# A change to a kernel

A Trainium2 kernel in Tile. Each change is traced through the code before it is run; then its result is given, and at the end why.

## The inputs

From the reference program:

~~~python
D_MODEL = 2048
BATCH = 1
SEQ = 256
DEPTH = 1
HEAD_DIM = 64
BLOCK_Q = 128
SWA_HEADS = 16
SWA_KV_HEADS = 2
SWA_WINDOW = 128
NSA_HEADS = 16
NSA_KV_HEADS = 2
CMP_BLOCK = 32
CMP_STRIDE = 16
CMP_HIDDEN = 256
SEL_BLOCK = 64
SEL_TOPK = 16
SEL_LOCAL = 2
NSA_WINDOW = 512
REL_BUCKETS = 32
REL_MAX_DIST = 4096
REL_HEADS = SWA_HEADS + NSA_HEADS
MEM_LEN = 256
XA_HEADS = 4
XA_HEAD_DIM = 128
D_FF = 4 * D_MODEL
DN_ALPHA = (2.0 * DEPTH) ** 0.25
DN_BETA = (8.0 * DEPTH) ** -0.25
LN_EPS = 1e-5
NEG_INF = -1e30
FORCE_SCORE = 1e4
SPLIT_SIZES = (SWA_HEADS * HEAD_DIM, SWA_KV_HEADS * HEAD_DIM, SWA_KV_HEADS * HEAD_DIM, NSA_HEADS * HEAD_DIM,
               NSA_KV_HEADS * HEAD_DIM, NSA_KV_HEADS * HEAD_DIM, NSA_KV_HEADS * HEAD_DIM,
               NSA_KV_HEADS * HEAD_DIM, NSA_KV_HEADS * HEAD_DIM, NSA_KV_HEADS * HEAD_DIM,
               3 * NSA_HEADS, 2 * D_MODEL)
kernel_name = "hybrid_swa_sink_nsa_gated_deepnorm"
~~~

The reference program's inputs, by name, type and shape:

~~~text
x: float32 [1, 256, 2048]
mem: float32 [1, 256, 2048]
w_in: float32 [1, 2048, 7216]
attn_sinks: float32 [1, 16]
rel_bias_table: float32 [32, 32]
cmp_pos_k: float32 [1, 32, 64]
cmp_w1_k: float32 [1, 2048, 256]
cmp_w2_k: float32 [1, 256, 64]
cmp_pos_v: float32 [1, 32, 64]
cmp_w1_v: float32 [1, 2048, 256]
cmp_w2_v: float32 [1, 256, 64]
w_branch_swa: float32 [1, 1024, 2048]
w_branch_nsa: float32 [1, 1024, 2048]
w_mix_out: float32 [1, 2048, 2048]
ln1_g: float32 [1, 2048]
ln1_b: float32 [1, 2048]
xa_w_q: float32 [1, 2048, 512]
xa_w_kv: float32 [1, 2048, 1024]
xa_w_o: float32 [1, 512, 2048]
ln2_g: float32 [1, 2048]
ln2_b: float32 [1, 2048]
mlp_w1: float32 [1, 2048, 8192]
mlp_w2: float32 [1, 8192, 2048]
ln3_g: float32 [1, 2048]
ln3_b: float32 [1, 2048]
~~~

## The kernel

This version passes the check below. Parts that the changes do not touch are left out, as marked.

~~~python
import math
from contextlib import ExitStack
import numpy as np
import concourse.bass as bass
import concourse.tile as tile
from concourse import mybir
from concourse._compat import with_exitstack
from concourse.masks import make_identity
F32 = mybir.dt.float32
F32R = mybir.dt.float32r
AF = mybir.ActivationFunctionType
OP = mybir.AluOpType
AX = mybir.AxisListType.X
PSUM = bass.MemoryType.PSUM
P = 128
S = 256
D = 2048
KD = D // P
# ... lines 19 to 22 left out
COL_QA, COL_KA, COL_VA, COL_QB = 0, 1024, 1152, 1280
COL_KC, COL_KS = 2304, 2560
COL_GA, COL_GB = 3120, 5168
RAW_BUFS = 5
AHEAD = 3
CMP_AT = 7
CHUNK = 1072
def fp(ap):
    return ap.bitcast(F32)
class Chunk:
    def __init__(self, loads, n, mm, pre=None, with_split=None, post=None, cap=AHEAD, extra=None):
# ... lines 34 to 39 stand in the diff
    def add(self, gen, label):
        self.active.append([gen, label, next(gen)])
    def job(self, gen, label):
        self.jobs.append((gen, label))
    def phase(self, which):
        if which == "pe":
            self.slots += 1
        if which == "pe" and self.jobs and not (self.jobs[0][1] == "nsa" and self.slots % 6 == 0):
            gen, label = self.jobs.pop(0)
            self.add(gen, label)
# ... lines 50 to 56 left out
    def require(self, *labels):
        while any(i[1] in labels for i in self.active) or any(j[1] in labels for j in self.jobs):
            self.phase("ev")
            self.phase("pe")
    def take(self, name):
        while name in self.locks:
            yield "pe"
        self.locks.add(name)
# ... lines 65 to 67 left out
def layer(ctx: ExitStack, tc: tile.TileContext, x, mem, w_in, attn_sinks, rel_bias_table,
          cmp_pos_k, cmp_w1_k, cmp_w2_k, cmp_pos_v, cmp_w1_v, cmp_w2_v, w_branch_swa, w_branch_nsa,
          w_mix_out, ln1_g, ln1_b, xa_w_q, xa_w_kv, xa_w_o, ln2_g, ln2_b, mlp_w1, mlp_w2, ln3_g, ln3_b,
# ... lines 71 to 73 left out
    x, mem, w_in, out = x[0], mem[0], w_in[0], out[0]
    side = Side()
    box = {}
    const = ctx.enter_context(tc.tile_pool(name="const", bufs=1))
    stream = ctx.enter_context(tc.tile_pool(name="stream", bufs=1))
    big = ctx.enter_context(tc.tile_pool(name="big", bufs=1))
    psum = ctx.enter_context(tc.tile_pool(name="psum", bufs=1, space=PSUM))
    def slot(i, shape, dt, name):
        return big.tile(shape, dt, tag=f"T{i}", name=name)
    def bank(tag, name, shape=(P, 512), bufs=None):
        return psum.tile(list(shape), F32, tag=tag, name=name, bufs=bufs or (4 if tag == "acc" else 1))
    idle = const.tile([P, P], F32R, name="idle")
    nc.vector.memset(fp(idle), 0.0)
    def keep_warm(n, tag):
        if n:
            ps = bank(tag, "warm")
# ... lines 90 to 102 left out
    chunks = []
    evac_first = set()
    def two(ap):
        return ap.rearrange("p (a b) -> p a b", a=2)
    state = {"load": 0, "split": 0}
    raws, hs, ls, consumed = {}, {}, {}, set()
    def emit_load():
        c = state["load"]
        raw = stream.tile([P, CHUNK], F32, tag="raw", name="raw", bufs=RAW_BUFS)
        for dst, src in chunks[c].loads:
# ... lines 113 to 163 left out
    def mm_w(acc, xh, xl, h, l, first, last, opens=None, closes=None, cols=None):
# ... lines 165 to 172 left out
    def block_x(w, kt, n0, n, lhs, evac, tags=("acc",) * 4, pre=None, pres=None, with_split=None, rows_last=0, extra=()):
# ... lines 174 to 176 left out
        box = {}
        chunkwise = rows_last < 6
        for k0 in range(0, kt, a_k):
            def mm(h, l, k0=k0):
                if k0 == 0:
                    tiles = [bank(tags[j], "acc") for j in range(2 * nb)]
                    box["acc"] = {(s, b): tiles[s * nb + b][:, :bw] for s in range(2) for b in range(nb)}
                if rows_last and k0 >= kt - rows_last:
                    held = box.setdefault("held", [])
                    held.append((k0, h, l))
                    if chunkwise and k0 < kt - 1:
                        for b in range(nb):
                            mm_rows(held[-1:], 0, b)
                    if k0 == kt - 1:
                        for s in range(2):
                            for b in range(nb):
                                mm_rows(held[-1:] if s == 0 and chunkwise else held, s, b)
                                evac({(s, b): box["acc"][s, b]})
                    return
                for a in range(a_k):
                    k = k0 + a
                    xh, xl = lhs(k)
                    mm_x(box["acc"], lambda s: xh[:, s * P:(s + 1) * P], lambda s: xl[:, s * P:(s + 1) * P],
                         h, l, [(a * n + b * bw, a * n + (b + 1) * bw) for b in range(nb)], k == 0, k == kt - 1)
            def mm_rows(held, s, b):
                a = box["acc"][s, b]
                for k, h, l in held:
# ... lines 204 to 207 left out
                    nc.tensor.matmul(a, lhsT=xl, rhs=h, start=False, stop=k == kt - 1)
            def post():
                evac({(s, b): box["acc"][s, b] for s in range(2) for b in range(nb)})
            if a_k == 1:
                loads = [(lambda r: r[:, :n], row_src(w, k0, n0, n))]
            else:
                loads = [(lambda r: r[:, :1024].rearrange("p (a n) -> p a n", a=a_k),
                          w[k0 * P:(k0 + a_k) * P, n0:n0 + n].rearrange("(a p) n -> p a n", p=P))]
            chunks.append(Chunk(loads, 1024, mm, pre=pres[k0] if pres else pre if k0 == 0 else None,
                                with_split=(lambda k0=k0: with_split(k0, a_k)) if with_split else None,
# ... lines 218 to 223 stand in the diff
        box = {}
        for k0 in range(0, KD, a_k):
            def mm(h, l, k0=k0):
                if k0 == 0:
                    tiles = [bank(tags[j], "acc") for j in range((nt + 1) // 2)]
                    box["t"] = tiles
                    box["acc"] = [tiles[t // 2][:, (t % 2) * S:(t % 2 + 1) * S] for t in range(nt)]
                for a in range(a_k):
                    k = k0 + a
                    xh, xl = rhs(k)
                    mm_w(box["acc"], xh, xl, h[:, a * n:(a + 1) * n], l[:, a * n:(a + 1) * n], k == 0, k == KD - 1)
            def post():
                evac(box["t"])
            if a_k == 1:
                loads = [(lambda r: r[:, :n], row_src(w, k0, n0, n))]
            else:
                loads = [(lambda r: r[:, :1024].rearrange("p (a n) -> p a n", a=a_k),
                          w[k0 * P:(k0 + a_k) * P, n0:n0 + n].rearrange("(a p) n -> p a n", p=P))]
            chunks.append(Chunk(loads, 1024, mm, pre=pre if k0 == 0 else None,
                                post=post if k0 + a_k == KD else None))
    flip = {"n": 0}
    def copy_any(out_, in_, scale=None):
        flip["n"] ^= 1
        if flip["n"]:
            if scale is None:
                nc.scalar.copy(out_, in_)
            else:
                nc.scalar.mul(out_, in_, scale)
        else:
            if scale is None:
                nc.vector.tensor_copy(out_, in_)
            else:
                nc.vector.tensor_scalar(out_, in_, scale, None, op0=OP.mult)
    def hilo(h_ap, l_ap, src, scale=None):
        if scale is None:
            nc.scalar.copy(h_ap, src)
            nc.vector.tensor_sub(l_ap, src, fp(h_ap))
# ... lines 261 to 267 stand in the diff
            ps = bank(tag, "tr")
            for k in range(2):
                for s in range(2):
# ... lines 271 to 285 stand in the diff
    tab = pa.tile([32, 32], F32, name="tab")
    early = slot(3, [P, 4096], F32, "early")
    kraw = early[:, :768].rearrange("p (i s) -> p i s", i=3)
    oneh, umsk, usb = (early[:32, 768 + 384 * i:1152 + 384 * i] for i in range(3))
    posd = [early[:32, 1920 + P * i:2048 + P * i] for i in range(2)]
# ... lines 291 to 294 left out
    post = early[:, 3904:3968].rearrange("p (i c) -> p i c", i=2)
# ... lines 296 to 303 left out
    for i, pos in enumerate((cmp_pos_k, cmp_pos_v)):
# ... lines 305 to 310 left out
    def load_bias(u):
        t = pa.tile([P, 4, S], F32, tag="tbias", name="tbias", bufs=2)
# ... lines 313 to 316 left out
    def small_start():
        for _ in range(4):
            yield "pe"
        yield from side.take("mi")
        ps = bank("mi", "ups")
        nc.tensor.matmul(ps[:32, :384], lhsT=tab, rhs=oneh, start=True, stop=True)
        for i in range(2):
            nc.tensor.transpose(ps[:, 384 + 32 * i:416 + 32 * i], posd[i], ident[:32, :32])
        yield "ev"
        nc.vector.tensor_add(usb, ps[:32, :384], umsk)
        nc.vector.tensor_copy(post, ps[:, 384:448].rearrange("p (i j) -> p i j", i=2))
        side.give("mi")
# ... lines 329 to 339 left out
    blk = slot(2, [P, 2, KD, 32], F32, "blk")
    bst = slot(4, [P, KD, P], F32R, "bst")
# ... lines 342 to 344 left out
    nc.gpsimd.memset(blk, 0.0)
    hid = {}
    kc = pa.tile([P, 2, 2, 16], F32R, name="kc")
    vcs = pa.tile([P, 2, P], F32R, name="vcs")
    bdh = pa.tile([P, 4, P], F32R, name="bdh")
# ... lines 350 to 357 stand in the diff
            return ap.rearrange("p (a n) -> p a n", a=2)
        return [(lambda r: halves(r[:, :1024])[:, :, :P], halves(rows[:, COL_KA:COL_KA + 256])),
                (lambda r: r[:, 128:384], rows[:, COL_KC:COL_KC + 256]),
                (lambda r: halves(r[:, 384:896])[:, :, :P], halves(rows[:, COL_KS:COL_KS + 256])),
                (lambda r: r[:, 944:1072], rows[:, COL_KS + 256:COL_KS + 384]),
                (lambda r: r[:, 768:944], rows[:, COL_KS + 384:COL_KS + 560])]
    cbox = {}
    def stacks():
        for i, (kh, kl, c0) in enumerate(((kah, kal, 0), (ksh, ksl, 0), (ksh, ksl, S))):
            for g in range(2):
                src = kraw[64 * g:64 * g + 64, i, :]
                for half in (g, 1 - g):
                    o = slice(64 * half, 64 * half + 64)
                    nc.scalar.mul(kh[o, g, c0:c0 + S], src, 0.125)
                same = fp(kh[64 * g:64 * g + 64, g, c0:c0 + S])
                for half in (g, 1 - g):
                    o = slice(64 * half, 64 * half + 64)
                    nc.vector.scalar_tensor_tensor(kl[o, g, c0:c0 + S], src, 0.125, same, op0=OP.mult,
                                                   op1=OP.subtract)
                yield "ev"
        nc.vector.tensor_scalar(gt, gt, 1.0, 0.5, op0=OP.add, op1=OP.mult)
    def compress_blocks():
        cps = cbox["c"]
        for i in range(2):
            v = cps[:, i * S:(i + 1) * S].rearrange("p (c j t) -> p t j c", j=8, t=2)
            pv = post[:, i, :].rearrange("p (j t) -> p t j", t=2)
            for g in range(2):
                gr = slice(64 * g, 64 * g + 64)
# ... lines 386 to 410 left out
    def make_c():
        for k in range(KD):
            def mm(h, l, k=k):
                if k == 0:
                    cbox["acc"] = [bank("acc", "acc") for _ in range(4)]
                    cbox["c"] = bank("o", "acc")
                a = cbox["acc"]
                xh, xl = xk(k)
                first, last = k == 0, k == KD - 1
                mm_x({(0, 0): a[0][:, :432], (1, 0): a[1][:, :432]},
                     lambda s: xh[:, s * P:(s + 1) * P], lambda s: xl[:, s * P:(s + 1) * P], h, l, [(512, 944)],
                     first, last)
                outs = [a[2][:, :S], cbox["c"][:, :S], cbox["c"][:, S:], a[2][:, S:], a[3][:, :S]]
                mm_w(outs, xh, xl, h, l, first, last, (0, 1, 4), (2, 3, 4), (0, 128, 256, 384, 944))
            def post():
                a = cbox["acc"]
                evac_c({"x0": a[0][:, :432], "x1": a[1][:, :432], "w0": a[2], "w1": a[3]})
            chunks.append(Chunk(kv_loads(k), 1072, mm, post=post if k == KD - 1 else None))
    def make_cmp():
        def chunk(i, k0):
            def mm(h, l):
                if i == 0 and k0 == 0:
                    hid["ps"] = bank("lg", "hid")
                o = hid["ps"][:, i * S:(i + 1) * S]
                for a in range(4):
                    k = k0 + a
                    for part in (h, l):
                        nc.tensor.matmul(o, lhsT=bst[:, k, :], rhs=part[:, a * S:(a + 1) * S],
                                         start=k == 0 and part is h, stop=k == KD - 1 and part is l)
            w1 = (cmp_w1_k, cmp_w1_v)[i][0]
            return Chunk([(lambda r: r[:, :1024].rearrange("p (a n) -> p a n", a=4),
                           w1[k0 * P:(k0 + 4) * P, :].rearrange("(a p) n -> p a n", p=P))], 1024, mm,
                         pre=lambda: side.require("cblk"),
                         post=(lambda: side.add(compress(), "compress")) if i == 1 and k0 == KD - 4 else None)
        return [chunk(i, k0) for i in range(2) for k0 in range(0, KD, 4)]
    def compress():
# ... lines 447 to 449 left out
        nc.vector.tensor_copy(hs_[:, S:], hid["ps"][:, S:])
        yield "pe"
        yield from side.take("mi")
        ps = [bank("mi", "hidt"), bank("pt", "hidt")]
        for i in range(2):
            r = slice(64 * i, 64 * i + 64)
            for j in range(2):
                nc.tensor.matmul(ps[i][:, 32 * j:32 * j + 32], lhsT=hs_[r, (2 * i + j) * P:(2 * i + j + 1) * P],
                                 rhs=sel[r], start=True, stop=True)
        yield "ev"
        side.give("mi")
        hx, hq = early[:, 2688:2816], early[:, 2816:2944]
        nc.scalar.copy(hx[:, :64], ps[0][:, :64])
        nc.vector.tensor_copy(hx[:, 64:], ps[1][:, :64])
        nc.vector.tensor_mul(hq, hx, hx)
        nc.vector.tensor_scalar(hq, hq, 0.044715, 1.0, op0=OP.mult, op1=OP.add)
        nc.vector.tensor_mul(hq, hq, hx)
        yield "ev"
        nc.scalar.activation(hq, hq, AF.Tanh, scale=GELU_C)
        nc.vector.scalar_tensor_tensor(ht.rearrange("p t c -> p (t c)"), hq[:, :64], 1.0, hx[:, :64], op0=OP.add,
                                       op1=OP.mult)
        nc.vector.scalar_tensor_tensor(hx[:, 64:], hq[:, 64:], 1.0, hx[:, 64:], op0=OP.add, op1=OP.mult)
# ... lines 472 to 474 left out
        yield from side.take("mi")
        ps = bank("mi", "kvc")
        for t in range(2):
            nc.tensor.matmul(ps[:, :32], lhsT=w2k[:, t, :], rhs=ht[:, t, :], start=t == 0, stop=t == 1)
        for g in range(2):
            for t in range(2):
                nc.tensor.matmul(ps[:, 64 + 64 * g:128 + 64 * g],
                                 lhsT=hr[:, t, g].rearrange("p h c -> p (h c)"), rhs=w2v[:, t, :],
                                 start=t == 0, stop=t == 1)
        yield "ev"
# ... lines 485 to 495 stand in the diff
                if (e == 0 and b % 2 == 0) or qs is qs_b:
                    yield "ev"
                src = raw[64 * e:64 * e + 64, 2 * b:2 * b + 2, :]
                h_ap = qs[64 * e:64 * e + 64, 4 * b + e:4 * b + e + 3:2, :]
                l_ap = qs[64 * (1 - e):64 * (1 - e) + 64, 4 * b + e:4 * b + e + 3:2, :]
                nc.scalar.copy(h_ap, src)
                (nc.gpsimd if e else nc.vector).tensor_sub(l_ap, src, fp(h_ap))
    qs_a = qs_b = None
    yt = {}
    class Unit:
        pass
    def unit(u):
        n = Unit()
        n.u, n.nsa, n.g, n.h0 = u, u >= 4, (u % 4) // 2, 4 * (u % 4)
        n.qs = qs_b if n.nsa else qs_a
        n.o = {}
        return n
    def o_bank(n, s):
        n.o[s] = bank(("mi", "o")[s], "o")
        return n.o[s]
    def softmax_job(n, s, qk, regions, order, pv, gate=None, sink=None, first=False, stop=False, done=False, last=False):
        yield "pe"
        lg = bank("lg", "lg")
        for c, w, h, rh, rl in qk:
            o = lg[:, c:c + w]
            if len(rh.shape) == 3:
                o = two(o)
# ... lines 523 to 527 left out
        st = pa.tile([P, 4, 4], F32, tag="st", name="st", bufs=6)
# ... lines 529 to 538 left out
        nc.vector.tensor_scalar(nm, mx, -1.0, None, op0=OP.mult)
# ... lines 540 to 542 left out
        for i, (c, w, h) in enumerate(regions):
# ... lines 544 to 550 left out
        if gate is not None:
            smv = two(sm) if len(gate.shape) == 3 else sm
# ... lines 553 to 556 left out
        pt = bank("pt", "pt")
        for i, b in enumerate(order):
            nc.tensor.transpose(pt[:, i * P:(i + 1) * P], p[:, b * P:(b + 1) * P], ident)
        yield "ev"
        pth = pa.tile([P, 512], F32R, tag="pth", name="pth", bufs=2)
        ptl = pa.tile([P, 512], F32R, tag="ptl", name="ptl", bufs=2)
        hilo(pth, ptl, pt)
        yield "pe"
        o = o_bank(n, s) if first else n.o[s]
        for i, (c, w, v, oc) in enumerate(pv):
            nc.tensor.matmul(o[:, oc:oc + w], lhsT=v, rhs=pth[:, c:c + w], start=first and i == 0, stop=False)
            nc.tensor.matmul(o[:, oc:oc + w], lhsT=v, rhs=ptl[:, c:c + w], start=False, stop=stop and i == len(pv) - 1)
        if done:
# ... lines 570 to 576 stand in the diff
            nc.scalar.copy(yl, o[64:128, :])
            yield "ev0"
            for e in range(2):
                a, b = (t.rearrange("p (k e q) -> p e k q", k=2, e=2)[:, e] for t in (o[0:64, :], yl))
                nc.vector.tensor_add(y[64 * e:64 * e + 64], a, b)
            yield "ev0"
            k0 = 2 * (n.u % 4)
            th, tl = yt[name]
            hilo(th[:, k0:k0 + 2, s * P:(s + 1) * P], tl[:, k0:k0 + 2, s * P:(s + 1) * P], y)
    def swa_unit(u):
        n = unit(u)
        g = n.g
        for hp in range(2):
            hh = (2 * hp, 2 * hp + 1)
            side.job(softmax_job(
                n, 1, [(i * S, S, h, kah[:, g, :], kal[:, g, :]) for i, h in enumerate(hh)],
                [(i * S, S, h) for i, h in enumerate(hh)], (0, 2, 1, 3),
# ... lines 594 to 599 left out
    def cmp_job(n):
        yield "pe"
        g = n.g
        lg = bank("lg", "lgc")
# ... lines 604 to 608 left out
        p = pa.tile([P, 2, 4, 32], F32, tag="pc", name="pc", bufs=2)
# ... lines 610 to 631 left out
        pt = bank("pt", "ptc")
# ... lines 633 to 636 left out
        nc.scalar.copy(ptt[:, :S], pt[:, :S])
        for s in (1, 0):
            yield "ev0"
            for h in range(4):
                r = slice(32 * h, 32 * h + 32)
                hilo(bdh[r, h, :], bdl[r, h, :], ptt[r, s * P:(s + 1) * P])
            yield "pe"
            o = o_bank(n, s)
            for part in (bdh, bdl):
                nc.tensor.matmul(o, lhsT=vcs[:, g, :], rhs=part.rearrange("p h q -> p (h q)"), start=part is bdh,
                                 stop=False)
    def nsa_unit(u):
        n = unit(u)
        g = n.g
        side.job(cmp_job(n), "nsa")
        for b in range(2):
            for hp in range(2):
                hh = (2 * hp, 2 * hp + 1)
                cols = slice(b * S, b * S + S)
                side.job(softmax_job(
                    n, 1, [(i * S, S, h, ksh[:, g, cols], ksl[:, g, cols]) for i, h in enumerate(hh)],
                    [(i * S, S, h) for i, h in enumerate(hh)], (0, 2, 1, 3),
                    [(t * S, S, vs[:, t, 1 + b, g, :], hp * S) for t in range(2)],
                    gate=gt[:, 1].rearrange("p (h j) -> p j h", j=3)[:, 1 + b, n.h0 + 2 * hp:n.h0 + 2 * hp + 2],
                    stop=b == 1 and hp == 1, done=b == 1 and hp == 1), "nsa")
        def rk(t):
            return two(t[:, g, :])[:, :, :P]
        for hp in range(2):
            hh = (2 * hp, 2 * hp + 1)
            side.job(softmax_job(
                n, 0, [(i * S, S, h, rk(ksh), rk(ksl)) for i, h in enumerate(hh)],
                [((2 * i + b) * P, P, h) for i, h in enumerate(hh) for b in range(2)], (0, 2, 1, 3),
                [(b * S, S, vs[:, 0, 1 + b, g, :], hp * S) for b in range(2)],
# ... lines 670 to 676 stand in the diff
            yield from stack_q(qs_a, raw)
            for u in range(4):
# ... lines 679 to 685 stand in the diff
            yield from stack_q(qs_b, raw)
            yield "ev"
            for u in range(4, 8):
# ... lines 689 to 698 stand in the diff
        return box["m"]
    def evac_ga(n0):
        def evac(acc):
            m = merged()
            for (s, b), a in acc.items():
                c = n0 + 512 * b
                nc.scalar.activation(m[:, s, c:c + 512], a, AF.Tanh, scale=0.5)
        return evac
    def evac_ba(n0):
        def evac(acc):
            m = merged()
            for (s, b), a in acc.items():
                c = n0 + 512 * b
                nc.vector.scalar_tensor_tensor(m[:, s, c:c + 512], m[:, s, c:c + 512], 1.0, a, op0=OP.add, op1=OP.mult)
        return evac
    def load_rows(dst, src):
        for c in range(0, D, 512):
            yield "ev"
            nc.sync.dma_start(out=dst[:, :, c:c + 512], in_=src[:, c:c + 512].rearrange("(s p) n -> p s n", p=P))
    def swap_pools():
        side.require("swa", "nsa", "stacks")
        pa_cm.__exit__(None, None, None)
        box["pbcm"] = tc.tile_pool(name="pb", bufs=1, reuse_waits="tile")
        pb = box["pb"] = box["pbcm"].__enter__()
        box["memraw"] = pb.tile([P, 2, D], F32, tag="memraw", name="memraw")
        side.add(load_rows(box["memraw"], mem), "memload")
    def evac_gb(n0):
        def evac(acc):
            for (s, b), a in acc.items():
                t = box["tb", s, b] = box["pb"].tile([P, 512], F32, tag="xptt", name="tb", bufs=4)
                nc.scalar.activation(t, a, AF.Tanh, scale=0.5)
        return evac
    def evac_bb(n0):
        def evac(acc):
            m = merged()
            for (s, b), a in acc.items():
                c = n0 + 512 * b
                t = box["pb"].tile([P, 512], F32, tag="xp", name="gtmp", bufs=3)
# ... lines 737 to 748 stand in the diff
        return lambda k: (yt[name][0][:, k, :], yt[name][1][:, k, :])
    for n0 in (0, 1024):
        block_x(w_in, KD, COL_GA + n0, 1024, xk, evac_ga(n0))
        block_x(w_branch_swa[0], 8, n0, 1024, yk("a"), evac_ba(n0), pre=lambda: side.require("swa"))
        if n0:
            evac_first.add(len(chunks) - 1)
    for n0 in (0, 1024):
# ... lines 756 to 761 stand in the diff
        side.require("mt0")
        pb = box["pb"]
        box["res"] = slot(0, [P, 2, D], F32, "res")
        side.add(load_rows(box["res"], x), "xload")
        box["kt"] = pb.tile([P, 4, S], F32, name="kt")
        box["v"] = pb.tile([P, 2, 512], F32, name="v")
        box["qt"] = pb.tile([P, 4, S], F32, name="qt")
        box["oth"] = pb.tile([P, 4, S], F32R, name="oth")
        box["otl"] = pb.tile([P, 4, S], F32R, name="otl")
        def memt():
# ... lines 772 to 781 stand in the diff
            r = box["res"]
            for (s, b), a in acc.items():
                c = n0 + 512 * b
                nc.vector.scalar_tensor_tensor(r[:, s, c:c + 512], r[:, s, c:c + 512], scale, a, op0=OP.mult,
                                               op1=OP.add)
            if between:
                between(s, c // 512)
            for (s, b), a in acc.items():
                c = n0 + 512 * b
                nc.vector.bn_stats(stats[:, s, c // 512, :], r[:, s, c:c + 512])
            if after:
                after(s, c // 512)
        return evac
    def norm_stats(s, eps):
        nc.vector.bn_aggr(mv[:, s, :], stats[:, s])
        nc.vector.tensor_scalar(mv[:, s, 1:2], mv[:, s, 1:2], eps, None, op0=OP.add)
        nc.gpsimd.tensor_tensor(rstd[:, s, 0:1], mv[:, s, 1:2], mhalf, OP.pow)
    def norm_shift(s):
        nc.vector.scalar_tensor_tensor(rstd[:, s, 1:2], mv[:, s, 0:1], -1.0, rstd[:, s, 0:1], op0=OP.mult, op1=OP.mult)
    def norm_a(s, c0, w, add=None, mul=None):
        v = box["res"][:, s, c0:c0 + w]
        gb = box["gb"]
        nc.scalar.activation(v, v, AF.Identity, scale=rstd[:, s, 0:1], bias=rstd[:, s, 1:2])
        (mul or nc.vector).tensor_mul(v, v, gb[:, 0, c0:c0 + w])
        (add or nc.gpsimd).tensor_add(v, v, gb[:, 1, c0:c0 + w])
    def norm_early(s, c0, w):
        v = box["res"][:, s, c0:c0 + w]
        nc.vector.scalar_tensor_tensor(v, v, mv[:, s, 0:1], box["gb"][:, 0, c0:c0 + w], op0=OP.subtract, op1=OP.mult)
    def norm_late(s, c0, w):
        v = box["res"][:, s, c0:c0 + w]
        nc.vector.scalar_tensor_tensor(v, v, rstd[:, s, 0:1], box["gb"][:, 1, c0:c0 + w], op0=OP.mult, op1=OP.add)
    def norm_t(ss, c0, w, tag):
        ps = bank(tag, "ntr")
        for i, s in enumerate(ss):
            for k in range(w // P):
                nc.tensor.transpose(ps[:, i * w + k * P:i * w + (k + 1) * P], box["res"][:, s, c0 + k * P:c0 + (k + 1) * P],
                                    ident)
        return ps
    def norm_c(ss, c0, w, ps):
# ... lines 821 to 827 stand in the diff
        for j, (ss, c, w) in enumerate(items):
            ps = norm_t(ss, c, w, tags[j % len(tags)])
            yield "ev"
            norm_c(ss, c, w, ps)
            if j + 2 < len(items):
                for s in items[j + 2][0]:
# ... lines 834 to 844 stand in the diff
            norm_shift(s)
        def g():
            yield "ev"
            items = [((s,), 512 * c, 512) for c in range(4) for s in range(2)]
            norm_a(0, 0, 512)
# ... lines 850 to 852 left out
            yield from norm_rest(items, ("lg", "pt"))
        side.add(g(), "ln1")
    def mix_pre():
        side.require("mt1024")
    def mix_half():
        side.require("memt")
        box["gb"] = slot(1, [P, 2, D], F32, "gb1")
        bload(box["gb"][:, 0], ln1_g)
        bload(box["gb"][:, 1], ln1_b)
    block_x(w_mix_out[0], KD, 0, 1024, mk, evac_res(0, 2 * ALPHA), pre=begin_mix)
    evac_first.add(len(chunks) - 1)
# ... lines 864 to 877 stand in the diff
        return evac
    def evac_v(n0):
        def evac(acc):
            for (s, b), a in acc.items():
                nc.scalar.copy(box["v"][:, s, n0:n0 + a.shape[1]], a)
        return evac
    def xa_job(h):
        pb = box["pb"]
        yield "pe"
        lg = bank("lg", "xlg")
        for s in range(2):
            nc.tensor.matmul(lg[:, s * S:(s + 1) * S], lhsT=box["qt"][:, h, s * P:(s + 1) * P], rhs=box["kt"][:, h, :],
                             start=True, stop=True)
        yield "ev"
        st = pb.tile([P, 3, 2], F32, tag="xst", name="xst", bufs=4)
        p = pb.tile([P, 2, S], F32, tag="xp", name="xp", bufs=3)
        nc.vector.reduce_max(st[:, 0], two(lg), axis=AX)
        nc.vector.tensor_scalar(st[:, 1], st[:, 0], -1.0, None, op0=OP.mult)
# ... lines 896 to 899 left out
        for s in range(2):
            nc.vector.tensor_scalar(p[:, s], p[:, s], st[:, 2, s:s + 1], None, op0=OP.mult)
        yield "pe"
        pt = bank("pt", "xpt")
        for s in range(2):
            for m in range(2):
                nc.tensor.transpose(pt[:, (2 * m + s) * P:(2 * m + s + 1) * P], p[:, s, m * P:(m + 1) * P], ident)
        yield "ev"
        ptt = pb.tile([P, 2, S], F32, tag="xptt", name="xptt", bufs=4)
        copy_any(ptt, two(pt))
        if h == 2:
            yield "pe"
            yield "ev"
        yield "pe"
        o = bank("mi" if h == 3 else "o", "xo")
        for m in range(2):
# ... lines 916 to 925 stand in the diff
        bload(box["gb"][:, 0], ln2_g)
        bload(box["gb"][:, 1], ln2_b)
    def after_wo(s, b):
        if b == 3:
# ... lines 930 to 937 stand in the diff
        norm_late(1, 0, 256)
        norm_a(0, 256, 256, mul=nc.gpsimd)
        norm_c((0,), 0, 256, ps)
        ps = norm_t((1,), 0, 256, "pt")
        norm_early(1, 256, 256)
        norm_late(1, 256, 256)
        norm_c((1,), 0, 256, ps)
        norm_shift(1)
        def g():
# ... lines 947 to 951 left out
            yield from norm_rest(items, ("lg", "pt"))
        side.add(g(), "ln2")
        side.phase("ev")
        box["pbcm"].__exit__(None, None, None)
        box["pccm"] = tc.tile_pool(name="pc", bufs=1, reuse_waits="tile")
        box["pc"] = box["pccm"].__enter__()
    def between_wo(s, b):
        if (s, b) == (1, 2):
            norm_shift(0)
            norm_a(0, 0, 256, mul=nc.gpsimd)
    def mlp_tiles(f):
        if f == 0:
            side.require("ln2")
            box["a"] = [slot(1, [P, KD, S], F32, "a0"), slot(3, [P, KD, S], F32, "a1"),
                        slot(5, [P, KD, S], F32, "a2"), box["pc"].tile([P, KD, S], F32, name="a3")]
    def ok(k):
        return box["oth"][:, k, :], box["otl"][:, k, :]
    block_x(xa_w_o[0], 4, 0, 1024, ok, evac_res(0, ALPHA),
            pres=[pre_wo] + [lambda h=h: side.require(f"xa{h}") for h in range(1, 4)])
    def spare(j):
        if j == 0:
            box["spare"] = box["pb"].tile([P, 4, 1024], F32R, tag="memraw", name="spare")
        return box["spare"][:, 2 * j], box["spare"][:, 2 * j + 1]
    block_x(xa_w_o[0], 4, 1024, 1024, ok, evac_res(1024, ALPHA, after_wo, between_wo), rows_last=4,
            extra=[lambda j=j: spare(j) for j in range(2)])
    def evac_a(f):
# ... lines 978 to 991 stand in the diff
            h = box["pc"].tile([P, S], F32R, tag="ah", name="ah", bufs=8)
            l = box["pc"].tile([P, S], F32R, tag="al", name="al", bufs=8)
            src = box["a"][k // KD][:, k % KD, :]
            nc.scalar.copy(h, src)
            nc.vector.tensor_sub(l, src, fp(h))
            ahl[k] = (h, l)
    def load_gb3():
        box["gb"] = slot(2, [P, 2, D], F32, "gb3")
# ... lines 1000 to 1024 left out
    block_x(mlp_w2[0], 64, 0, 1024, lambda k: ahl[k], evac_res(0, ALPHA), with_split=split_a, pre=load_gb3)
    block_x(mlp_w2[0], 64, 1024, 1024, lambda k: ahl[k], evac_res(1024, ALPHA, finish), tags=alt, with_split=split_a,
            rows_last=6, extra=[lambda: [box["pc"].tile([P, 1024], F32R, tag=f"{t}x", name=f"{t}x", bufs=2)
# ... lines 1028 to 1033 left out
    def x_side():
        yield "pe"
        for m in range(1, 8):
            ps = bank("lg" if m % 2 else "pt", "xtr")
            for k in range(2):
                for s in range(2):
# ... lines 1040 to 1048 stand in the diff
    run_chunks()
    box["pccm"].__exit__(None, None, None)
_INS = ["x", "mem", "w_in", "attn_sinks", "rel_bias_table", "cmp_pos_k", "cmp_w1_k", "cmp_w2_k", "cmp_pos_v",
        "cmp_w1_v", "cmp_w2_v", "w_branch_swa", "w_branch_nsa", "w_mix_out", "ln1_g", "ln1_b", "xa_w_q", "xa_w_kv",
        "xa_w_o", "ln2_g", "ln2_b", "mlp_w1", "mlp_w2", "ln3_g", "ln3_b"]
_BUCKET_STARTS = (16, 23, 32, 46, 64, 91, 128, 182)
def _shape_constants():
    dist = np.arange(384) - 127
    onehot = np.zeros((32, 384), np.float32)
    for i, d in enumerate(dist):
        if 0 <= d < S:
            onehot[d if d < 16 else 15 + sum(d >= s for s in _BUCKET_STARTS), i] = 1.0
# ... lines 1061 to 1064 left out
def kernel(**inputs):
    import concourse.bacc as _bacc
    from concourse.bass_utils import run_bass_kernel_spmd as _run
# ... lines 1068 to 1070 left out
    for name, a in inputs.items():
        a = np.ascontiguousarray(a)
        arrays[f"in_{name}_dram"] = a
        args.append(nc.dram_tensor(f"in_{name}_dram", a.shape, mybir.dt.from_np(a.dtype), kind="ExternalInput").ap())
    args.append(nc.dram_tensor("out_0_dram", (1, S, D), F32, kind="ExternalOutput").ap())
# ... lines 1076 to 1079 left out
~~~

## The check

Each version is built for the chip and then run in the instruction-level simulator with its race detector on. The run must end, and the outputs must be finite and agree with the reference within bounds. A version can fail by a data race, a semaphore race, a deadlock, NaN or inf, wrong values, a read of memory that it has not written, or a refusal by the build. The simulator fills memory that was never written with NaN and refuses most reads of bytes that still belong to an earlier tile. Tile gives a tile its slot at its first write; tiles of one tag take their slots in the order in which the code first writes them, while other ready work may be reordered; a deadlock over slots is found when the kernel is built.

## Change 1, to the kernel above

~~~diff
--- before.py
+++ after.py
@@ -34,6 +34,16 @@
         self.loads, self.n, self.mm = loads, n, mm
         self.pre, self.with_split, self.post, self.cap = pre, with_split, post, cap
         self.extra = extra
+class Parts:
+    def __init__(self, *tiles):
+        self.tiles = list(tiles)
+    def part(self, i, k0, k1):
+        return self.tiles[k0 // 8][:, k0 % 8:(k1 - 1) % 8 + 1, i, :]
+    def __call__(self, k):
+        t = self.tiles[k // 8][:, k % 8]
+        return t[:, 0, :], t[:, 1, :]
+    def both(self, k):
+        return self.tiles[k // 8][:, k % 8].rearrange("p i s -> p (i s)")
 class Side:
     def __init__(self):
         self.jobs, self.active, self.locks, self.slots = [], [], set(), 0
@@ -218,6 +228,30 @@
                                 post=post if k0 + a_k == kt and not rows_last else None,
                                 cap=kt - 1 - k0 + len(extra) if k0 >= kt - rows_last else AHEAD,
                                 extra=extra[k0 - kt + rows_last] if 0 <= k0 - kt + rows_last < len(extra) else None))
+    def block_b(w, n0, rhs, evac, tags=("acc",) * 4, pre=None):
+        box = {}
+        for k0 in range(0, KD, 2):
+            def mm(h, l, k0=k0):
+                if k0 == 0:
+                    box["t"] = [bank(tag, "acc") for tag in tags]
+                for a in range(2):
+                    k = k0 + a
+                    for t, o in enumerate(box["t"]):
+                        c = slice((4 * a + t) * P, (4 * a + t + 1) * P)
+                        nc.tensor.matmul(o, lhsT=h[:, c], rhs=rhs.both(k), start=k == 0, stop=False)
+                        nc.tensor.matmul(o[:, :S], lhsT=l[:, c], rhs=rhs(k)[0], start=False, stop=k == KD - 1)
+            def post():
+                evac(box["t"])
+            loads = [(lambda r: r[:, :1024].rearrange("p (a n) -> p a n", a=2),
+                      w[k0 * P:(k0 + 2) * P, n0:n0 + 512].rearrange("(a p) n -> p a n", p=P))]
+            chunks.append(Chunk(loads, 1024, mm, pre=pre if k0 == 0 else None, post=post if k0 + 2 == KD else None))
+    def halves(dst, t, scale=None):
+        if scale is None:
+            nc.scalar.copy(dst, t[:, S:])
+            nc.vector.tensor_add(dst, t[:, :S], dst)
+        else:
+            nc.scalar.mul(dst, t[:, S:], scale)
+            nc.vector.scalar_tensor_tensor(dst, t[:, :S], scale, dst, op0=OP.mult, op1=OP.add)
     def block_w(w, n0, n, rhs, evac, tags=("acc",) * 4, pre=None):
         nt = n // P
         a_k = 1024 // n
@@ -261,7 +295,7 @@
         else:
             nc.scalar.mul(h_ap, src, scale)
             nc.vector.scalar_tensor_tensor(l_ap, src, scale, fp(h_ap), op0=OP.mult, op1=OP.subtract)
-    def transpose_pairs(src, th, tl, pairs, tag):
+    def transpose_pairs(src, parts, pairs, tag):
         for m in pairs:
             if tag == "mi":
                 yield from side.take(tag)
@@ -271,15 +305,16 @@
                     c = (2 * m + k) * P
                     nc.tensor.transpose(ps[:, (2 * k + s) * P:(2 * k + s + 1) * P], src[:, s, c:c + P], ident)
             yield "ev"
-            hilo(th[:, 2 * m:2 * m + 2, :], tl[:, 2 * m:2 * m + 2, :], ps.rearrange("p (k s) -> p k s", k=2))
+            hilo(parts.part(0, 2 * m, 2 * m + 2), parts.part(1, 2 * m, 2 * m + 2), ps.rearrange("p (k s) -> p k s", k=2))
             if tag == "mi":
                 side.give(tag)
             yield "pe"
     pa_cm = tc.tile_pool(name="pa", bufs=1, reuse_waits="tile")
     pa = pa_cm.__enter__()
     xraw = slot(5, [P, 2, D], F32, "xraw")
-    xth = slot(0, [P, KD, S], F32R, "xth")
-    xtl = slot(1, [P, KD, S], F32R, "xtl")
+    def parts_tile(i, name):
+        return slot(i, [P, KD // 2, 2, S], F32R, name)
+    xk = Parts(parts_tile(0, "xt0"), parts_tile(1, "xt1"))
     def load_x(c0, c1, eng=nc.sync):
         eng.dma_start(out=xraw[:, :, c0:c1], in_=x[:, c0:c1].rearrange("(s p) n -> p s n", p=P))
     load_x(0, 256)
@@ -350,8 +385,6 @@
     bdl = pa.tile([P, 4, P], F32R, name="bdl")
     nc.gpsimd.memset(fp(bdh), 0.0)
     nc.gpsimd.memset(fp(bdl), 0.0)
-    def xk(k):
-        return xth[:, k, :], xtl[:, k, :]
     def kv_loads(k):
         rows = w_in[k * P:(k + 1) * P]
         def halves(ap):
@@ -485,11 +518,13 @@
         side.give("mi")
         hilo(kc[:, :, 0, :], kc[:, :, 1, :], two(ps[:, :32]), 0.0625)
         hilo(vcs[:, :, 0:64], vcs[:, :, 64:128], two(ps[:, 64:192]), 0.5)
-    def evac_q(i, tiles):
-        raw = slot(4 + i, [P, 8, S], F32, f"qraw{i}")
+    qraw = {}
+    def evac_q(i, j, tiles):
+        if j == 0:
+            qraw[i] = slot(5 - i, [P, 8, S], F32, f"qraw{i}")
         for b, t in enumerate(tiles):
-            copy_any(raw[:, 2 * b:2 * b + 2, :], two(t))
-        return raw
+            halves(qraw[i][:, 4 * j + b, :], t)
+        return qraw[i]
     def stack_q(qs, raw):
         for b in range(4):
             for e in range(2):
@@ -570,7 +605,7 @@
             yield "ev"
             name = "b" if n.nsa else "a"
             if name not in yt:
-                t = slot(4 + n.nsa, [P, 2, 8, S], F32R, "yt")
+                t = slot(5 - n.nsa, [P, 2, 8, S], F32R, "yt")
                 yt[name] = (t[:, 0], t[:, 1])
             yl = pa.tile([64, 512], F32, tag="yl", name="yl", bufs=1)
             y = pa.tile([P, 2, P], F32, tag="y", name="y", bufs=1)
@@ -670,7 +705,7 @@
                 gate=gt[:, 0].rearrange("p (h j) -> p h j", j=3)[:, n.h0 + 2 * hp:n.h0 + 2 * hp + 2, 1:3],
                 stop=hp == 1, done=hp == 1, last=hp == 1), "nsa")
     def evac_qa(tiles):
-        raw = evac_q(0, tiles)
+        raw = evac_q(0, 1, tiles)
         def begin():
             nonlocal qs_a
             qs_a = slot(2, [P, 16, S], F32R, "qs_a")
@@ -679,7 +714,7 @@
                 swa_unit(u)
         side.add(begin(), "swa")
     def evac_qb(tiles):
-        raw = evac_q(1, tiles)
+        raw = evac_q(1, 1, tiles)
         def begin():
             nonlocal qs_b
             qs_b = slot(3, [P, 16, S], F32R, "qs_b")
@@ -689,10 +724,14 @@
                 nsa_unit(u)
         side.add(begin(), "nsa")
     make_c()
-    block_w(w_in, COL_QA, 1024, xk, evac_qa)
+    block_b(w_in, COL_QA, xk, lambda tiles: evac_q(0, 0, tiles))
+    evac_first.add(len(chunks) - 1)
+    block_b(w_in, COL_QA + 512, xk, evac_qa)
     for i, ch in enumerate(make_cmp()):
         chunks.insert(KD + CMP_AT + 1 + 2 * i, ch)
-    block_w(w_in, COL_QB, 1024, xk, evac_qb, pre=lambda: side.require("stacks"))
+    block_b(w_in, COL_QB, xk, lambda tiles: evac_q(1, 0, tiles), pre=lambda: side.require("stacks"))
+    evac_first.add(len(chunks) - 1)
+    block_b(w_in, COL_QB + 512, xk, evac_qb)
     def merged():
         if "m" not in box:
             box["m"] = slot(2, [P, 2, D], F32, "merged")
@@ -737,12 +776,11 @@
                 nc.vector.scalar_tensor_tensor(t, box["tb", s, b], 1.0, a, op0=OP.add, op1=OP.mult)
                 nc.gpsimd.tensor_add(m[:, s, c:c + 512], m[:, s, c:c + 512], t)
             if n0 == 0:
-                box["mth"] = slot(3, [P, KD, S], F32R, "mth")
-                box["mtl"] = slot(4, [P, KD, S], F32R, "mtl")
+                box["mt"] = Parts(parts_tile(3, "mt0"), parts_tile(5, "mt1"))
             def g():
                 for _ in range(3):
                     yield "pe"
-                yield from transpose_pairs(m, box["mth"], box["mtl"], range(n0 // 256, n0 // 256 + 4), "mi")
+                yield from transpose_pairs(m, box["mt"], range(n0 // 256, n0 // 256 + 4), "mi")
             side.add(g(), f"mt{n0}")
         return evac
     def yk(name):
@@ -756,6 +794,7 @@
         block_x(w_in, KD, COL_GB + n0, 1024, xk, evac_gb(n0), pre=swap_pools if n0 == 0 else None)
         block_x(w_branch_nsa[0], 8, n0, 1024, yk("b"), evac_bb(n0))
         evac_first.add(len(chunks) - 1)
+    me, hk = Parts(), Parts()
     def bload(dst, src):
         nc.gpsimd.dma_start(out=dst, in_=src[0:1, :].to_broadcast([P, D]))
     def begin_mix():
@@ -772,10 +811,10 @@
             yield "pe"
             for _ in range(7):
                 yield "pe"
-            box["meth"] = slot(5, [P, KD, S], F32R, "meth")
+            me.tiles.append(parts_tile(4, "met0"))
             side.require("mt1024")
-            box["metl"] = slot(2, [P, KD, S], F32R, "metl")
-            yield from transpose_pairs(box["memraw"], box["meth"], box["metl"], range(8), "mi")
+            me.tiles.append(parts_tile(2, "met1"))
+            yield from transpose_pairs(box["memraw"], me, range(8), "mi")
         side.add(memt(), "memt")
     def evac_res(n0, scale, after=None, between=None):
         def evac(acc):
@@ -821,7 +860,7 @@
         k0, k1 = c0 // P, (c0 + w) // P
         for i, s in enumerate(ss):
             rows = slice(s * P, (s + 1) * P)
-            hilo(box["hth"][:, k0:k1, rows], box["htl"][:, k0:k1, rows],
+            hilo(hk.part(0, k0, k1)[:, :, rows], hk.part(1, k0, k1)[:, :, rows],
                  ps[:, i * w:(i + 1) * w].rearrange("p (k s) -> p k s", s=P))
     def norm_rest(items, tags):
         yield "pe"
@@ -834,11 +873,10 @@
                     norm_a(s, *items[j + 2][1:])
             yield "pe"
     def mk(k):
-        return box["mth"][:, k, :], box["mtl"][:, k, :]
+        return box["mt"](k)
     def after_mix(s, b):
         side.require("memt")
-        box["hth"] = slot(3, [P, KD, S], F32R, "h1th")
-        box["htl"] = slot(4, [P, KD, S], F32R, "h1tl")
+        hk.tiles = [parts_tile(3, "h1t0"), parts_tile(5, "h1t1")]
         for s in range(2):
             norm_stats(s, 4 * EPS)
         for s in range(2):
@@ -864,14 +902,10 @@
     chunks[-8].pre = mix_pre
     block_x(w_mix_out[0], KD, 1024, 1024, mk, evac_res(1024, 2 * ALPHA, after_mix), tags=("lg", "pt", "o", "mi"),
             pre=mix_half)
-    def mek(k):
-        return box["meth"][:, k, :], box["metl"][:, k, :]
-    def hk(k):
-        return box["hth"][:, k, :], box["htl"][:, k, :]
     def evac_t(name, scale):
         def evac(tiles):
             for b, t in enumerate(tiles):
-                copy_any(box[name][:, 2 * b:2 * b + 2, :], two(t), scale)
+                halves(box[name][:, b, :], t, scale)
             if name == "qt":
                 for h in range(4):
                     side.job(xa_job(h), f"xa{h}")
@@ -916,10 +950,11 @@
             nc.tensor.matmul(o[:, :S], lhsT=box["v"][:, m, h * P:(h + 1) * P], rhs=ptt[:, m, :], start=m == 0, stop=m == 1)
         yield "ev"
         hilo(box["oth"][:, h, :], box["otl"][:, h, :], o[:, :S])
-    block_w(xa_w_kv[0], 0, 512, mek, evac_t("kt", None))
-    block_x(xa_w_kv[0], KD, 512, 256, mek, evac_v(0))
-    block_w(xa_w_q[0], 0, 512, hk, evac_t("qt", 128 ** -0.5), pre=lambda: side.require("ln1"))
-    block_x(xa_w_kv[0], KD, 768, 256, mek, evac_v(256))
+    block_b(xa_w_kv[0], 0, me, evac_t("kt", None))
+    evac_first.add(len(chunks) - 1)
+    block_x(xa_w_kv[0], KD, 512, 256, me, evac_v(0))
+    block_b(xa_w_q[0], 0, hk, evac_t("qt", 128 ** -0.5), pre=lambda: side.require("ln1"))
+    block_x(xa_w_kv[0], KD, 768, 256, me, evac_v(256))
     def pre_wo():
         side.require("xa0")
         box["gb"] = slot(1, [P, 2, D], F32, "gb2")
@@ -930,8 +965,7 @@
             norm_stats(s, EPS)
         if (s, b) != (1, 3):
             return
-        box["hth"] = slot(2, [P, KD, S], F32R, "h2th")
-        box["htl"] = slot(4, [P, KD, S], F32R, "h2tl")
+        hk.tiles = [parts_tile(2, "h2t0"), parts_tile(4, "h2t1")]
         keep_warm(20, "mi")
         norm_early(1, 0, 256)
         ps = norm_t((0,), 0, 256, "lg")
@@ -978,14 +1012,23 @@
         def evac(tiles):
             mlp_tiles(f)
             for b, t in enumerate(tiles):
-                r = box["pc"].tile([P, 512], F32, tag="relu", name="relu", bufs=4)
+                r = box["pc"].tile([P, 512], F32, tag="relu", name="relu", bufs=2)
                 nc.scalar.activation(r, t, AF.Relu)
                 k = 8 * f + 2 * b
                 nc.gpsimd.tensor_mul(box["a"][k // KD][:, k % KD:k % KD + 2, :], two(r), two(r))
         return evac
+    def evac_b(f):
+        def evac(tiles):
+            for b, t in enumerate(tiles):
+                r = box["pc"].tile([P, S], F32, tag="sum", name="sum", bufs=4)
+                halves(r, t)
+                k = 4 * f + b
+                nc.vector.scalar_tensor_tensor(box["a"][k // KD][:, k % KD, :], r, 0.0, r, op0=OP.max, op1=OP.mult)
+        return evac
     alt = ("lg", "pt", "o", "mi")
-    for f in range(8):
-        block_w(mlp_w1[0], 1024 * f, 1024, hk, evac_a(f), tags=alt if f % 2 else ("acc",) * 4)
+    block_w(mlp_w1[0], 0, 1024, hk, evac_a(0))
+    for f in range(2, 16):
+        block_b(mlp_w1[0], 512 * f, hk, evac_b(f), tags=("acc",) * 4 if f % 2 else alt)
     ahl = {}
     def split_a(k0, n):
         for k in range(k0, k0 + n):
@@ -1040,9 +1083,9 @@
                     c = (2 * m + k) * P
                     nc.tensor.transpose(ps[:, (2 * k + s) * P:(2 * k + s + 1) * P], xraw[:, s, c:c + P], ident)
             yield "ev"
-            hilo(xth[:, 2 * m:2 * m + 2, :], xtl[:, 2 * m:2 * m + 2, :], ps.rearrange("p (k s) -> p k s", k=2))
+            hilo(xk.part(0, 2 * m, 2 * m + 2), xk.part(1, 2 * m, 2 * m + 2), ps.rearrange("p (k s) -> p k s", k=2))
             yield "pe"
-    for g in transpose_pairs(xraw, xth, xtl, range(1), "pt"):
+    for g in transpose_pairs(xraw, xk, range(1), "pt"):
         pass
     side.add(x_side(), "x")
     side.add(small_start(), "small")
~~~

### Trace

1. Hunks in order.
- `Parts`: a view over two tiles, `[:, k % 8, i, :]`.
- `block_b`, `halves`: new matmul block (four banks per block, pair rhs) and its evacuation.
- `transpose_pairs`, `xk`: targets become Parts; T0 and T1 now hold k 0..7 and k 8..15, each with high and low.
- `xk` function removed.
- `evac_q`: two calls per `qraw`, slot `5 - i` instead of `4 + i`.
- `yt`: slot `5 - n.nsa` instead of `4 + n.nsa`.
- `evac_qa`, `evac_qb`, and QA, QB as two `block_b` each, with two `evac_first` entries.
- `mt` to T3, T5 (was T3, T4); `me` to T4, T2 (was T5, T2); h1 to T3, T5 (was T3, T4); h2 stays T2, T4.
- `evac_t`: `halves` per bank; kv and q blocks.
- MLP: `relu` bufs 4 to 2, new tag `sum`, `evac_b`, 14 `block_b`.
- `x_side` and the first `transpose_pairs` call follow.

2. `Parts` shapes. `parts_tile` is `[P, 8, 2, 256]` F32R, 8*2*256*4 = 16384 bytes, the same as `[P, 16, 256]`. `part(0, 2, 4)` gives `tiles[0][:, 2:4, 0, :]`, [P,2,256]. `part(1, 14, 16)` gives `tiles[1][:, 6:(15 % 8)+1 = 8, 1, :]`. For k0=4, k1=8 the end is 7 % 8 + 1 = 8, so the four-block norm piece works. No printed span crosses k=8. `both(k)` merges [2,256] with strides 256 and 1, so it is contiguous. Closed.

3. `block_b` arithmetic. The load puts row block a at columns `a*512`. `c = (4a+t)*P` for a=1, t=3 is 896:1024, the last 128 columns. The first matmul gives W_h·x_h in columns 0:256 and W_h·x_l in 256:512; the second adds W_l·x_h into 0:256. `halves` adds the two column halves: the three products of a hi/lo split. Contraction covers k 0..15 over eight chunks. Output is 512 fp32 columns, one bank, the limit in the Trainium skill's PSUM page. The index arithmetic holds.

4. Do the PSUM bits hold? At k=0 `start=True` clears the bank's bits and writes 512 columns; the second matmul with `start=False` on 0:256 finds the bits set and adds. Each `o` has its own bank, so no other group clears it. Columns 256:512 never see `stop=True`. Does that leave them unreadable? The Trainium skill's PSUM page says that `last_mm` has no observable effect. The printed softmax code likewise closes a bank only with its last region's matmul. Closed for values.

5. Operand legality of `halves`: `nc.scalar.copy(dst, t[:, S:])` reads PSUM to SBUF; `tensor_add(dst, t[:, :S], dst)` has one PSUM and one SBUF input. The skill's PSUM page allows VectorE only one tensor from PSUM; exactly one is used. The scaled form gives t0*scale + t1*scale. The in-place write has the same access pattern. In `evac_b` the output goes to `box["a"]`, both inputs are `r`, and max(r,0)*r equals relu squared. The two engines read one bank in turn, since the add needs `dst` from the copy. Closed.

6. Name clash: `kv_loads` keeps its own local `halves(ap)`, which shadows the new one only inside that function. `xk`, `me` and `hk` are objects with `__call__`, as `rhs(k)` and `lhs(k)` need. `me` is appended and `hk.tiles` reassigned, so no `nonlocal` is needed.

7. Chunk indices. `make_c` gives 0..15, the first QA block 16..23, and `evac_first` gets 23. The second QA block takes 24..31, then eight inserts go at 24, 26, .. 38, all above 23, so entry 23 stays right. The second QA block ends at 39. QB is 40..47 and 48..55, with entry 47 recorded after the inserts. The total of 32 weight chunks matches two 16-chunk blocks.

8. Slot T5. Order of first writes: xraw, qraw0 (post of chunk 23), yt a, mt1, h1t1, a2. Could xraw still have readers coded after chunk 23? Its readers are the transposes in `transpose_pairs` and `x_side`, which fill k 0..15 of `xk`; `make_c` at chunk 15 reads k=15, so they stand before it. qraw0 is read by `stack_q(qs_a, raw)`, finished in `begin` before `swa_unit` queues jobs, and yt a is written only by those. yt a's last reader is the swa branch block at n0=1024, which ends before the GB loop; mt1 is first written after `evac_bb(0)`. mt1's readers are the mix matmuls, ahead of `after_mix`. h1t1 is read by the q block; a2 comes in the MLP. Closed.

9. Slot T4: bst, qraw1, yt b, met0, h2t1. bst is read by the compression matmuls, the last at chunk 38. qraw1's first write is the post of chunk 47. Had qraw0 stayed on T4, its write at chunk 23 would have preceded bst's readers at 24..38; the `5 - i` avoids that. yt b follows `stack_q(qs_b, raw)`. Its last reader is the nsa block at n0=1024; `memt` starts in `begin_mix`, the pre of the next block. Because mt1 sits on T5, yt b is not displaced while that block reads it. met0 is last read by the V block at 768, before the output projection whose `after_wo` writes h2t1. Closed.

10. T2 and T3. T2: blk, qs_a, merged, met1, h2t0, gb3. met1 is appended after `side.require("mt1024")`, so merged's readers are coded. In `transpose_pairs` both tiles are in the list before m=0, so `tiles[1]` exists for m=4. T3: early, qs_b, mt0, h1t0, a1, in an order unchanged at each step. No reader comes after its successor's first write.

11. `qraw` contents: j=0 writes blocks 0..3, j=1 writes 4..7, and `evac_qa` calls `evac_q(0, 1, tiles)` then `stack_q`, which reads 2b:2b+2 for b 0..3, i.e. 0..7. All are written. The dict is filled at j=0, first in chunk order.

12. Accumulator banks. Tag `acc` has four buffers and each `block_b` takes all four, so the next block's first matmul waits for the previous post and is best coded after it. Is that order kept? `run_chunks` is left out, but the passing kernel has neighbours that both take all four, GA then the swa branch, with no `evac_first` entry between them. The new pairs (QA halves, kt then V, V then q, MLP f=15 then `mlp_w2`) have the same relation.

13. MLP tags: f=0 acc, f=2 alt, f=3 acc, .. f=14 alt, f=15 acc; `mlp_w2` acc then alt. `mlp_tiles(0)` in `evac_a(0)` requires ln2 and makes `box["a"]` before `evac_b(2)`. Coverage: `evac_a(0)` writes k 0..7; `evac_b` writes 4f+b, 8..11 at f=2, 60..63 at f=15. All 64 are filled once. Chunks: 16 + 14*8 = 128, as before.

14. Space: `relu` falls from 4*2048 to 2*2048 bytes and `sum` adds 4*1024; 8192 before and after. T slots keep 16384 bytes at most. `sum` rotates with `r` last read in the same iteration, so four buffers cannot cycle.

15. kt and qt: 512 columns, four banks, `box[name][:, b, :]` for b 0..3 of [P,4,S]; the scale is applied to both halves. The `xa` jobs are queued after all four.

16. Weighing. No fault was found. The riskiest new access is the early write of qraw0 into T5 at chunk 23, closed by the `make_c` read of `xk(k)` at k=15, which needs every xraw transpose coded first. What remains is the unseen `run_chunks` handling of `evac_first`. The forecast is that the version passes.

Verdict before the run: it passes the check (chance of passing: 87 in 100).

### Result

The version passed the check. It also gave the right result on a Trainium2 chip.

## Why change 1 passed

A near version deadlocked:

~~~text
DeadlockException: Deadlock detected!
Tile raw_971 (needed by I-972, InstDMACopy from kernel.py::123) is waiting for a slot of tag 'raw' (without tag= or offset=, a tile's tag is its name) of pool 'stream' (bufs=5); all of that tag's slots are held by raw_813, raw_843, raw_873, raw_901, raw_924.
Tile qraw0_958 (needed by I-959, InstTensorCopy from kernel.py::250) is waiting for a slot of tag 'T4' of pool 'big' (bufs=1); all of that tag's slots are held by bst_119.
[cut]
~~~

From that version to this one:

~~~diff
--- before.py
+++ after.py
@@ -522,5 +522,5 @@
     def evac_q(i, j, tiles):
         if j == 0:
-            qraw[i] = slot(4 + i, [P, 8, S], F32, f"qraw{i}")
+            qraw[i] = slot(5 - i, [P, 8, S], F32, f"qraw{i}")
         for b, t in enumerate(tiles):
             halves(qraw[i][:, 4 * j + b, :], t)
@@ -606,5 +606,5 @@
             name = "b" if n.nsa else "a"
             if name not in yt:
-                t = slot(4 + n.nsa, [P, 2, 8, S], F32R, "yt")
+                t = slot(5 - n.nsa, [P, 2, 8, S], F32R, "yt")
                 yt[name] = (t[:, 0], t[:, 1])
             yl = pa.tile([64, 512], F32, tag="yl", name="yl", bufs=1)
@@ -777,5 +777,5 @@
                 nc.gpsimd.tensor_add(m[:, s, c:c + 512], m[:, s, c:c + 512], t)
             if n0 == 0:
-                box["mt"] = Parts(parts_tile(3, "mt0"), parts_tile(4, "mt1"))
+                box["mt"] = Parts(parts_tile(3, "mt0"), parts_tile(5, "mt1"))
             def g():
                 for _ in range(3):
@@ -812,5 +812,5 @@
             for _ in range(7):
                 yield "pe"
-            me.tiles.append(parts_tile(5, "met0"))
+            me.tiles.append(parts_tile(4, "met0"))
             side.require("mt1024")
             me.tiles.append(parts_tile(2, "met1"))
@@ -877,5 +877,5 @@
     def after_mix(s, b):
         side.require("memt")
-        hk.tiles = [parts_tile(3, "h1t0"), parts_tile(4, "h1t1")]
+        hk.tiles = [parts_tile(3, "h1t0"), parts_tile(5, "h1t1")]
         for s in range(2):
             norm_stats(s, 4 * EPS)
~~~

Why it holds: a `T4` slot has one buffer (pool `big`, `bufs=1`), and `bst = slot(4, ...)` is read by the compression matmuls inserted at chunks 24 to 38. Splitting the QA projection in two moved the first write of `qraw0` forward to the post of chunk 23, ahead of those matmuls. This is the place where the change could most easily have broken.

`qraw[i] = slot(5 - i, ...)` puts `qraw0` on T5, whose earlier tile `xraw` has its readers coded before chunk 23. It puts `qraw1` on T4, first written at the post of chunk 47, after the last reader of `bst` at chunk 38.

With `slot(4 + i, ...)` the near version printed that `qraw0_958` waits for T4, held by `bst_119`, while `raw_971` waits with five `raw` tiles held. The likely cycle, whose full chain the message does not print: `bst` is freed only by matmuls that need later `raw` tiles, and those need chunks consumed beyond the stalled evacuation.

The rule is in the message (a tile waits until its tag's slot is released) and in the code's order. The near version gave no program, so nothing of it reached a chip; this version passed there.

The trace in hindsight. The forecast was right. Step 9 decided it: it names `qraw0` on T4 at chunk 23 before the `bst` readers at 24 to 38, the clash in the near version's message; step 8 clears T5.

Step 12 is false where it says the new pairs "have the same relation" as a pair with no `evac_first` entry between. The QA halves have entry 23 between them, and kt then V has one too. V, 256 columns wide, takes two banks by `2 * nb`, since `evac_v` writes one width per `s`. Nor does each `block_b` take `acc`: the MLP blocks with even `f` take `alt`, as step 13 says.

Step 9 gives a false reason where it says that `yt` b is kept because `mt1` sits on T5. `mt1` holds k 8 to 15, which only the job added by `evac_bb(1024)` writes, and that job is coded after the matmuls of the block that reads `yt` b.

Step 12 also rested on the left-out `run_chunks`, as did step 8's order of the transposes. The pass settles the `evac_first` doubt for this build.

To carry over. When a projection is split so that its first evacuation is coded earlier, list each single-buffer slot's tiles in order of first write, and check that the previous tile's last reader is coded before the new first write.
